# A change to a kernel

A Trainium2 kernel in raw Bass. Each change is traced through the code before it is run; then its result is given, and at the end why.

## The inputs

From the reference program:

~~~python
D_MODEL = 1024
BATCH = 1
SEQ = 512
DEPTH = 1
C_CONV = 512
CONV_WIDTH = 31
RW_HEADS = 8
RW_HEAD_DIM = 64
RW_WIDTH = RW_HEADS * RW_HEAD_DIM
LORA_W = 32
LORA_A = 32
LORA_G = 96
N_BRANCH = 2
PK_HEADS = 8
PK_DIM = 256
PK_HALF = PK_DIM // 2
N_KEYS = 128
N_EXPERTS = N_KEYS * N_KEYS
PK_TOPK = 16
EXPERT_BLOCK = 128
NORM_EPS = 1e-6
LN_EPS = 1e-5
GN_EPS = 64e-5
COL_CONV = 2 * C_CONV
COL_RKV = 3 * RW_WIDTH
COL_LORA = LORA_W + LORA_A + LORA_G
COL_GATE = N_BRANCH * D_MODEL
D_IN = COL_CONV + COL_RKV + COL_LORA + COL_GATE
kernel_name = 'hybrid_conv_rwkv7_peer_block'
_drawn_inputs = setup_inputs
def setup_inputs(seed: int = 0) -> dict:
    key = jax.random.key(seed)
    ks = jax.random.split(key, 40)
    f32 = jnp.float32
    L = DEPTH
    def nrm(k, shape, std):
        return jax.random.normal(k, shape, f32) * std
    def ones_noise(k, shape, base=1.0):
        return base + 0.05 * jax.random.normal(k, shape, f32)
    return {
        'x': jax.random.normal(ks[0], (BATCH, SEQ, D_MODEL), f32),
        'norm_mix_g': ones_noise(ks[1], (L, D_MODEL)),
        'w_in': nrm(ks[2], (L, D_MODEL, D_IN), D_MODEL ** -0.5),
        'conv_dw': nrm(ks[3], (L, CONV_WIDTH, C_CONV), CONV_WIDTH ** -0.5),
        'conv_dw_b': nrm(ks[4], (L, C_CONV), 0.02),
        'conv_ln_g': ones_noise(ks[5], (L, C_CONV)),
        'conv_ln_b': nrm(ks[6], (L, C_CONV), 0.02),
        'conv_pw': nrm(ks[7], (L, C_CONV, D_MODEL), C_CONV ** -0.5),
        'conv_pw_b': nrm(ks[8], (L, D_MODEL), 0.02),
        'rw_mu': jax.random.uniform(ks[9], (L, COL_RKV + COL_LORA), f32),
        'rw_w0': jax.random.uniform(ks[10], (L, RW_WIDTH), f32, -5.0, -1.0),
        'rw_w2': nrm(ks[11], (L, LORA_W, RW_WIDTH), 0.3 * LORA_W ** -0.5),
        'rw_a0': nrm(ks[12], (L, RW_WIDTH), 0.1),
        'rw_a2': nrm(ks[13], (L, LORA_A, RW_WIDTH), LORA_A ** -0.5),
        'rw_g2': nrm(ks[14], (L, LORA_G, RW_WIDTH), LORA_G ** -0.5),
        'rw_k_k': ones_noise(ks[15], (L, RW_WIDTH), 0.85),
        'rw_k_a': ones_noise(ks[16], (L, RW_WIDTH)),
        'rw_r_k': nrm(ks[17], (L, RW_HEADS, RW_HEAD_DIM), 0.1),
        'rw_gn_g': ones_noise(ks[18], (L, RW_WIDTH)),
        'rw_gn_b': nrm(ks[19], (L, RW_WIDTH), 0.02),
        'rw_w_o': nrm(ks[20], (L, RW_WIDTH, D_MODEL), RW_WIDTH ** -0.5),
        'w_out': nrm(ks[21], (L, D_MODEL, D_MODEL), D_MODEL ** -0.5),
        'norm_ffn_g': ones_noise(ks[22], (L, D_MODEL)),
        'peer_wq': nrm(ks[23], (L, D_MODEL, PK_HEADS * PK_DIM), D_MODEL ** -0.5),
        'peer_keys': nrm(ks[24], (L, PK_HEADS, 2, N_KEYS, PK_HALF), PK_HALF ** -0.5),
        'peer_u': nrm(ks[25], (L, N_EXPERTS, D_MODEL), D_MODEL ** -0.5),
        'peer_v': nrm(ks[26], (L, N_EXPERTS, D_MODEL), 0.25),
        'norm_f_g': ones_noise(ks[27], (D_MODEL,)),
    }
def setup_inputs(seed=0):
    import zlib
    import numpy as np
    out = dict(_drawn_inputs(seed))
    spreads = {}
    factors = {'conv_dw_b': 3.136,
     'conv_ln_b': 4.842,
     'conv_pw_b': 3.677,
     'rw_w2': 5.589,
     'rw_a0': 3.529,
     'rw_k_k': 12.095,
     'rw_gn_g': 3.119,
     'rw_gn_b': 15.329,
     'conv_ln_g': 3.101,
     'norm_ffn_g': 3.207}
    for name, (base, spread) in spreads.items():
        noise = np.random.default_rng([zlib.crc32(name.encode()), seed]).standard_normal(out[name].shape)
        drawn = base * np.exp(spread * noise) if base else spread * noise
        out[name] = __import__('jax').numpy.asarray(drawn.astype(out[name].dtype))
    for name, factor in factors.items():
        out[name] = (out[name] * factor).astype(out[name].dtype)
    return out
~~~

## The kernel

This version passes the check below. Parts that the changes do not touch are left out, as marked.

~~~python
from contextlib import ExitStack
import numpy as np
import concourse.bass as bass
from concourse import mybir
F32 = mybir.dt.float32
F32R = mybir.dt.float32r
U32 = mybir.dt.uint32
ALU = mybir.AluOpType
ACT = mybir.ActivationFunctionType
AX = mybir.AxisListType
P = 128
D, T = 1024, 512
DC = D // P
CB = 512 // P
TAPS = 31
HEADS, HD = 8, 64
CHUNK = 64
TT = T // P
# ... lines 19 to 27 stand in the diff
VOFF = {}
_o = 0
for _n, _c in VEC:
    VOFF[_n] = _o
    _o += _c
NVEC = _o
W_RKV, W_CONV, W_MIX, W_OUT, W_Q = 0, 12, 20, 44, 52
NW = 68
WRAW, WSPL = 4, 2
MIX_ORDER = [("a", 0), ("b", 0), ("a", 1), ("b", 1)]
for _d in range(DC):
    MIX_ORDER += [("p", _d)] + ([("a", _d + 2), ("b", _d + 2)] if _d + 2 < DC else [])
G = 4
# ... lines 41 to 46 left out
def build(nc, xT, consts, reset, vecs, wlora, wall, w2a2, g2, keysT, uT, v_tab, w_dram, g_dram, yT):
    def at(name, kb, shape, dt=F32):
        return nc.alloc_sbuf_tensor_at(name, shape, dt, offset=16512 + int(kb * KB))
    cst = at("cst", 0, [P, NCONST, P])
# ... lines 51 to 80 left out
    kh = at("kh", 101, [P, 2, CB, P])
    rt = at("rt", 105, [P, 2, CB, P])
    be = at("be", 109, [P, 2, CB, P])
    ke = at("ke", 113, [P, 2, CB, P])
    ld = at("ld", 117, [P, CB, P])
    ep = at("ep", 119, [P, CB, P])
    em = at("em", 121, [P, CB, P])
    ex = at("ex", 123, [P, CB, P])
    aa = at("aa", 125, [P, CB, P])
    kn = at("kn", 127, [P, CB, P])
    k2 = at("k2", 129, [P, CB, P])
    bb = at("bb", 131, [P, CB, P])
    sqh = at("sqh", 133, [P, CB, P])
# ... lines 94 to 106 stand in the diff
    state = at("state", 203, [P, CB, P])
    sdec = at("sdec", 205, [P, CB, P])
    yt = r_in
    bonus = k_in
    cyH = at("cyH", 125, [P, CB, T], F32R)
    cyL = at("cyL", 133, [P, CB, T], F32R)
    oH = at("oH", 157, [P, CB, T], F32R)
    oL = at("oL", 165, [P, CB, T], F32R)
    mixH = at("mixH", 173, [P, DC, T], F32R)
    mixL = at("mixL", 44, [P, DC, T], F32R)
    sga = at("sga", 60, [P, 2, T])
    sgw = at("sgw", 64, [P, 2, T])
    ma = at("ma", 68, [P, T])
# ... lines 120 to 149 left out
    uH = at("uH", 28, [P, 2, DC, P], F32R)
    uL = at("uL", 36, [P, 2, DC, P], F32R)
    vraw = at("vraw", 44, [P, 2, G, 512])
    vH = at("vH", 60, [P, 4, 512], F32R)
    vL = at("vL", 68, [P, 4, 512], F32R)
    ge = at("ge", 84, [P, 2, T])
    af = at("af", 157, [P, 2, T])
    gl = at("gl", 161, [P, 2, PRE, T])
    wg = at("wg", 169, [P, 2, NTB, G, T_W])
    aH = at("aH", 125, [P, 2 * G, T], F32R)
    aL = at("aL", 141, [P, 2 * G, T], F32R)
    yo = at("yo", 12, [P, 2, T])
    sq3 = at("sq3", 16, [P, 2, T])
# ... lines 163 to 168 stand in the diff
    def bc1(a, n):
        return a.unsqueeze(2).broadcast_to([P, a.shape[1], n, a.shape[2]])
    def bc2(a, n):
        return a.unsqueeze(3).broadcast_to([P, a.shape[1], a.shape[2], n])
    def bc(col, n):
        return col.unsqueeze(2).broadcast_to([P, col.shape[1], n])
    with ExitStack() as ctx:
        def sem(name):
            return ctx.enter_context(nc.semaphore(name))
        bank = [ctx.enter_context(nc.psum_tensor(f"bank{i}", [P, 512], F32)) for i in range(8)]
        filled = [sem(f"bank{i}_filled") for i in range(8)]
        taken = [sem(f"bank{i}_taken") for i in range(8)]
        turn = {}
# ... lines 182 to 219 left out
        def wait_filled(eng, name):
            eng.wait_ge(filled[turn[name][0]], turn[name][1])
        def wait_taken(eng, name):
            eng.wait_ge(taken[turn[name][0]], turn[name][2])
        def fill_sem(name):
            return filled[turn[name][0]]
        def take_sem(name):
            return taken[turn[name][0]]
        def ps(name):
            return bank[turn[name][0]]
        @block.tensor
        def _(pe):
            def begin(name, b):
                if takes[b]:
                    pe.wait_ge(taken[b], takes[b])
                fills[b] += 1
                takes[b] += 1
                turn[name] = (b, fills[b], takes[b])
                return bank[b]
            def mm(out, lhsT, rhs, start=True, stop=True):
                return pe.matmul(out, lhsT, rhs, start=start, stop=stop, skip_group_check=True)
            def mm3(out, lH, lL, rH, rL, first, last):
                mm(out, lH, rH, first, False)
                mm(out, lH, rL, False, False)
                return mm(out, lL, rH, False, last)
            def project(name, b, n, xH, xL):
                o = begin(name, b)
# ... lines 247 to 250 left out
                last.then_inc(fill_sem(name), 1)
            def mean_square(name, b, sqt, nth):
                o = begin(name, b)
                fills[b] -= 1
                for c in range(DC):
                    pe.wait_ge(sq_ready, nth * DC + c + 1)
                    mm(o[:, :], C(C_M1024), sqt[:, c % 2, :], c == 0, c == DC - 1).then_inc(sq_used, 1)
# ... lines 258 to 261 left out
            for name, b, lo, n in (("lora_a", 1, 0, LW + LA), ("lora_b", 2, LW + LA, LG)):
                o = begin(name, b)
# ... lines 264 to 266 left out
                last.then_inc(fill_sem(name), 1)
            for n in range(W_MIX):
                project(f"w{n}", (3, 1)[n % 2], n, hH, hL)
            def conv_stats():
                o = begin("cmean", 2)
                for i in range(CB):
                    pe.wait_ge(conv_out, i + 1)
                    last = mm(o[:, :], C(C_M512), cy[:, i, :], i == 0, i == CB - 1)
# ... lines 275 to 278 left out
                o = begin("cvar", 2)
                for i in range(CB):
                    pe.wait_ge(cy_sq, i + 1)
                    last = mm(o[:, :], C(C_M512), glu[:, i, 0:T], i == 0, i == CB - 1)
# ... lines 283 to 286 left out
            def tile_bank():
                ring[0] += 1
                return ring[0] % 5
            def low_rank(t):
                ts_ = slice(t * P, (t + 1) * P)
                for name, r0, r1 in (("zw", 0, LW), ("za", LW, LW + LA)):
                    o = begin(f"{name}{t}", tile_bank())
                    for i in range(CB):
                        last = mm(o[:, i * P:(i + 1) * P], w2a2_s[r0:r1, i * P:(i + 1) * P], lwa[r0:r1, ts_])
                    last.then_inc(fill_sem(f"{name}{t}"), 1)
            def head_sum(name, s, t):
                o = begin(f"{name}{t}", tile_bank())
                pe.wait_ge(s, t + 1)
                mm(o[:, :], C(C_HEAD1), sqh[:, :, :].rearrange("p a b -> p (a b)")).then_inc(
                    fill_sem(f"{name}{t}"), 1)
            def token_major(t):
                pe.wait_ge(feats_ready, t + 1)
                for name, src in (("nkt", nkt[:, t % 2]), ("v", v_in[:, :, t * P:(t + 1) * P]),
                                  ("be", be[:, t % 2]), ("ke", ke[:, t % 2])):
                    o = begin(f"{name}T{t}", tile_bank())
# ... lines 307 to 312 stand in the diff
                for name, l, r in (("M", "n", "b"), ("MT", "b", "n"), ("ak", "k", "n"), ("rb", "b", "r"),
                                   ("rq", "k", "r")):
                    for par in range(2):
# ... lines 316 to 322 stand in the diff
                    for par in range(2):
# ... lines 324 to 372 stand in the diff
                else:
                    pe.wait_ge(state_ready, 1)
                for i in range(CB):
                    last = mm(o[rows, i * P:(i + 1) * P], w1t[:, t % 2, i, rows], state[:, i, :], False, i == CB - 1)
                last.then_inc(fill_sem(f"SA{c}"), 1)
                st = begin(f"ST{c}", 6)
                wait_taken(pe, f"keT{t}")
                for i in range(CB):
                    q = slice(i * P, (i + 1) * P)
                    mm(st[:, q], ke_tok[rows, t % 2, q], v_tok[rows, t % 2, q], i == 0, False)
                y = begin(f"Y{c}", 7)
                for i in range(CB):
                    mm(y[:, i * CHUNK:(i + 1) * CHUNK], state[:, i, :], rt[:, t % 2, i, rows], i == 0, False)
                wait_taken(pe, f"beT{t}")
                wait_taken(pe, f"SA{c}")
                for i in range(CB):
                    q = slice(i * P, (i + 1) * P)
                    last = mm(st[:, q], be_tok[rows, t % 2, q], sa[rows, q], False, i == CB - 1)
                last.then_inc(fill_sem(f"ST{c}"), 1)
                for par in range(2):
                    wait_taken(pe, f"rb{par}_{t}")
                    wait_taken(pe, f"rq{par}_{t}")
# ... lines 395 to 402 stand in the diff
            head_sum("rk", rk_ready, 0)
            token_major(0)
            for t in range(TT):
                more = t + 1 < TT
                products(t)
                invert(t)
                if more:
                    low_rank(t + 1)
                solved(t)
                if more:
                    head_sum("kn", sqk_ready, t + 1)
                chunk(2 * t)
                if more:
# ... lines 416 to 419 left out
            def mix_block(k):
# ... lines 421 to 426 left out
                for name, b, c0, xH, xL in ((f"pw{d}", 5, 0, cyH, cyL), (f"wo{d}", 6, CB, oH, oL)):
                    o = begin(name, b)
# ... lines 429 to 431 left out
                    last.then_inc(fill_sem(name), 1)
            conv_stats()
            wait_taken(pe, f"Y{2 * TT - 1}")
            for i in range(CB):
                o = begin(f"gmean{i}", 0)
                mm(o[:, :], C(C_HEADM), yt[:, i, :]).then_inc(filled[0], 1)
                if i in (1, 3):
                    mix_block(2 + i // 2)
                o = begin(f"gvar{i}", 1)
                pe.wait_ge(ysq_ready, i + 1)
                mm(o[:, :], C(C_HEADM), gsq[:, :]).then_inc(filled[1], 1)
                o = begin(f"gate{i}", 2)
                mm(o[:, :], g2_s[:, i * P:(i + 1) * P], lgs[:, :]).then_inc(filled[2], 1)
# ... lines 445 to 454 left out
            def key_scores(m):
                o = begin(f"sc{m}", 1 + m % 2)
                wait_taken(pe, f"q{m}")
                for t in range(TT):
                    last = mm(o[:, t * P:(t + 1) * P], qt[:, m % 2, t * P:(t + 1) * P], keys[:, m, :])
                last.then_inc(fill_sem(f"sc{m}"), 1)
# ... lines 461 to 480 left out
            for t in range(TT):
                for j, (name, src) in enumerate((("e1", ee[:, t, 0, :]), ("e2", ee[:, t, 1, :]),
                                                 ("gt", best[:, t].rearrange("p a b -> p (a b)")))):
                    o = begin(f"{name}T{t}", j)
                    pe.transpose(o[:, 0:P], src, C(C_ID)).then_inc(fill_sem(f"{name}T{t}"), 1)
# ... lines 486 to 488 left out
            with pe.Fori(0, NPRE // 8) as i:
                for j in range(4):
                    for b in range(4):
# ... lines 492 to 496 left out
                        for k in range(4):
                            last = mm(o[:, k * P:(k + 1) * P], oh2[:, b, k, :], rh[:, b, k, :])
# ... lines 499 to 529 left out
        def _(sp):
            sp.dma_start(xin[:, :, :], xT).then_inc(s_x, 16)
            sp.dma_start(cst[:, :, :], consts).then_inc(s_cst, 16)
# ... lines 533 to 558 left out
            def store_g(n, s):
                sp.wait_ge(gelu_ready, n + 3)
                dst = g_dram[n] if isinstance(n, int) else g_dram[bass.ds(n, 1)].rearrange("n p t -> p (n t)")
                sp.dma_start(dst, ge[:, s, :]).then_inc(g_stored[s], 16)
# ... lines 563 to 613 left out
        def _(act):
            def fn(out, in_, f, **kw):
                return act.activation(out, in_, f, **kw)
            def root(out, name, k):
                return fn(out, ps(name)[:, :], ACT.Sqrt, bias=vc("eps", k))
# ... lines 619 to 625 left out
            def split_h(n):
# ... lines 627 to 631 left out
                fn(wH[:, n % WSPL, :, :], wraw[:, n % WRAW, :, :], ACT.Copy).then_inc(wh_ready, 1)
            act.wait_ge(s_x, 16)
            for c in range(DC):
                if c >= 2:
                    act.wait_ge(sq_used, c - 1)
                fn(sq[:, c % 2, :], xin[:, c, :], ACT.Square).then_inc(sq_ready, 1)
            act.wait_ge(sq_used, DC)
            act.wait_ge(s_cst, 48)
            root(rs[:, :], "ms1", 0).then_inc(take_sem("ms1"), 1)
            act.wait_ge(s_lora, 16)
            fn(wloH[:, :, :], wlo[:, :, :], ACT.Copy).then_inc(wloh_ready, 1)
# ... lines 643 to 646 left out
            for name, n in (("lora_a", LW + LA), ("lora_b", LG)):
                wait_filled(act, name)
                fn(shift[0:n, slot, 1:], ps(name)[0:n, :], ACT.Copy).then_inc(take_sem(name), 1)
                slot += 1
            act.wait_ge(lora_shifted, 1)
            fn(lwa[0:LW, :], sgb[0:LW, :], ACT.Tanh).then_inc(lora_ready, 1)
            act.wait_ge(lora_shifted, 2)
            fn(lgs[:, :], sgb[0:LG, :], ACT.Sigmoid).then_inc(lora_ready, 1)
            for n in range(12):
# ... lines 656 to 660 left out
                fn(shift[:, n % 2, 1:], ps(f"w{n}")[:, :], ACT.Copy).then_inc(take_sem(f"w{n}"), 1)
                split_h(n + 2)
            for i in range(CB):
# ... lines 664 to 667 left out
                fn(sgb[:, :], ps(f"w{n}")[:, :], ACT.Sigmoid).then_inc(take_sem(f"w{n}"), 1)
# ... lines 669 to 671 left out
            def conv_squares():
                for i in range(CB):
# ... lines 674 to 677 left out
                    fn(glu[:, i, 0:T], cy[:, i, :], ACT.Square).then_inc(cy_sq, 1)
            def decay_and_a(t):
                for name, dst, col in (("zw", ld, "w0"), ("za", aa, "a0")):
# ... lines 681 to 683 left out
                    for i in range(CB):
                        last = fn(dst[:, i, :], ps(f"{name}{t}")[:, i * P:(i + 1) * P], ACT.Sigmoid,
                                  bias=vc(col, i))
                    last.then_inc(take_sem(f"{name}{t}"), 1)
            def kk_squares(t):
# ... lines 689 to 691 left out
                fn(sqh[:, :, :], kn[:, :, :], ACT.Square).then_inc(sqk_ready, 1)
            def root_and_exps(t):
                wait_taken(act, f"kn{t}")
                fn(be[:, t % 2], be[:, t % 2], ACT.Sqrt).then_inc(kn_root, 1)
                act.wait_ge(cum_ready, t + 1)
                fn(em[:, :, :], bb[:, :, :], ACT.Exp, scale=-1.0)
                fn(ep[:, :, :], bb[:, :, :], ACT.Exp)
                fn(ex[:, :, :], ex[:, :, :], ACT.Exp).then_inc(exps_ready, 1)
            def token_copies(t):
                for name, dst in (("nkt", nkt_tok), ("v", v_tok), ("be", be_tok), ("ke", ke_tok)):
                    wait_filled(act, f"{name}T{t}")
                    if t >= 2:
                        wait_filled(act, f"Y{2 * t - 3}")
                    fn(dst[:, t % 2, :], ps(f"{name}T{t}")[:, :], ACT.Copy).then_inc(take_sem(f"{name}T{t}"), 1)
            def chunk_copies(c):
                rows = slice(CHUNK * (c % 2), CHUNK * (c % 2) + CHUNK)
                wait_filled(act, f"SA{c}")
                if c:
                    wait_filled(act, f"Y{c - 1}")
                fn(sa[rows, :], ps(f"SA{c}")[rows, :], ACT.Copy).then_inc(take_sem(f"SA{c}"), 1)
                wait_filled(act, f"Y{c}")
                fn(yt[:, :, c * CHUNK:(c + 1) * CHUNK],
                   ps(f"Y{c}")[:, 0:CB * CHUNK].rearrange("p (a b) -> p a b", b=CHUNK), ACT.Copy).then_inc(
                       take_sem(f"Y{c}"), 1)
            decay_and_a(0)
            kk_squares(0)
            root_and_exps(0)
            token_copies(0)
            for t in range(TT):
# ... lines 721 to 731 stand in the diff
                    kk_squares(t + 1)
                chunk_copies(2 * t)
                if more:
                    root_and_exps(t + 1)
                chunk_copies(2 * t + 1)
                if more:
                    token_copies(t + 1)
            split_h(W_MIX)
            split_h(W_MIX + 1)
            for c in range(DC):
                fn(hH[:, c, :], h[:, c, :], ACT.Copy).then_inc(h_again, 1)
            conv_squares()
            def gate(k):
# ... lines 745 to 749 left out
                fn((sga if kind == "a" else sgw)[:, d % 2, :], ps(name)[:, :], ACT.Sigmoid).then_inc(
                    take_sem(name), 1)
# ... lines 752 to 755 left out
            root(rs[:, :], "cvar", 1).then_inc(take_sem("cvar"), 1)
            for i in range(CB):
                wait_taken(act, f"gmean{i}")
                fn(gsq[:, :], yt[:, i, :], ACT.Square).then_inc(ysq_ready, 1)
# ... lines 760 to 764 left out
                root(ma[:, :], f"gvar{i}", 2).then_inc(take_sem(f"gvar{i}"), 1)
            for i in range(CB):
                act.wait_ge(cy_norm, CB - 1 + i + 1)
                fn(glu[:, i, 0:T], cy[:, i, :], ACT.Sigmoid).then_inc(cy_sig, 1)
# ... lines 769 to 777 left out
            for c in range(DC):
# ... lines 779 to 781 left out
                fn(sq2[:, c % 2, :], x1[:, c, :], ACT.Square).then_inc(sq_ready, 1)
            act.wait_ge(sq_used, 2 * DC)
            root(rs2[:, :], "ms2", 0).then_inc(take_sem("ms2"), 1)
            for m in range(2 * PKH):
# ... lines 786 to 788 left out
                fn(qt[:, m % 2, :], ps(f"q{m}")[:, :], ACT.Copy).then_inc(take_sem(f"q{m}"), 1)
                split_h(W_Q + m + 2)
            def u_high(n, lap, slot):
# ... lines 792 to 794 left out
                fn(uH[:, slot % 2, :, :], uraw[:, slot, :, :], ACT.Copy).then_inc(uh_ready, 1)
            def gelu(n, s):
                act.wait_ge(scores_done, n + 1)
                fn(ge[:, s, :], bank[4 + s][:, :], ACT.Gelu).then_inc(gelu_ready, 1)
# ... lines 799 to 815 left out
            fn(best[:, :, :, :], best[:, :, :, :], ACT.Exp).then_inc(best_exp, 1)
            for t in range(TT):
                for j, name in enumerate(("e1", "e2", "gt")):
                    wait_filled(act, f"{name}T{t}")
                    fn(et[:, j, t * P:(t + 1) * P], ps(f"{name}T{t}")[:, 0:P], ACT.Copy).then_inc(
                        take_sem(f"{name}T{t}"), 1)
            act.sem_inc(wst_ready, 2)
            def w_batches(i, j):
                for b in range(4):
                    act.wait_ge(wmm_done, 4 + 16 * i + 4 * j + b + 1)
                    o = 4 * (4 * (j % 2) + b)
                    fn(wst[:, j // 2, :, o:o + 4].rearrange("p e t -> p t e"),
                       bank[6 + b % 2][:, :].rearrange("p (t e) -> p t e", t=4), ACT.Copy).then_inc(wst_ready, 1)
# ... lines 829 to 840 left out
            def a_high(q, par, g):
                act.wait_ge(act_ready, G * q + g + 1)
                fn(aH[:, par * G + g, :], af[:, g % 2, :], ACT.Copy).then_inc(ah_ready, 1)
            def v_high(q, u):
# ... lines 845 to 851 left out
                fn(vH[:, u % 4, :], vraw[:, u // G, u % G, :], ACT.Copy).then_inc(vh_ready, 1)
# ... lines 853 to 885 left out
            for c in range(DC):
# ... lines 887 to 889 left out
                fn(sq3[:, c % 2, :], x1[:, c, :], ACT.Square).then_inc(sq_ready, 1)
            act.wait_ge(sq_used, 3 * DC)
            root(rs3[:, :], "ms3", 0).then_inc(take_sem("ms3"), 1)
        @block.vector
        def _(dve):
            count = [0]
            def tick(ins):
                count[0] += 1
                ins.then_inc(dve_order, 1)
# ... lines 899 to 910 left out
            tick(tsc(omka[:, :], vc("ka", 0, CB), -1.0, 1.0, ALU.mult, ALU.add))
# ... lines 912 to 928 left out
            stt(sgb[0:64, :], sdiff[0:64, :], vc("mua", 0, 1, 64), shift[0:64, 0, 1:], ALU.mult, ALU.add).then_inc(
# ... lines 930 to 936 left out
            stt(sgb[0:LG, :], sdiff[0:LG, :], vc("mub", 0, 1, LG), shift[0:LG, 1, 1:], ALU.mult, ALU.add).then_inc(
                lora_shifted, 1)
            for n in range(12):
                dst = (r_in, k_in, v_in)[n // 4]
# ... lines 941 to 943 left out
                stt(dst[:, n % 4, :], sdiff[:, :], vc("mu", n), shift[:, n % 2, 1:], ALU.mult, ALU.add).then_inc(
# ... lines 945 to 948 left out
            for i in range(CB):
# ... lines 950 to 952 left out
                tt(glu[:, i, TAPS - 1:], ps(f"w{n + 1}")[:, :], sgb[:, :], ALU.mult).then_inc(take_sem(f"w{n + 1}"), 1)
# ... lines 954 to 958 left out
            def taps(k):
                for _ in range(k):
                    if done_taps[0] == CB * TAPS:
                        return
                    i, j = divmod(done_taps[0], TAPS)
                    done_taps[0] += 1
                    if j == 0:
                        ins = tsc(cy[:, i, :], glu[:, i, 0:T], vc("dw", i * TAPS), vc("dwb", i), ALU.mult, ALU.add)
                    else:
                        dve.wait_ge(dve_order, last_tap[0])
                        ins = stt(cy[:, i, :], glu[:, i, j:j + T], vc("dw", i * TAPS + j), cy[:, i, :],
                                  ALU.mult, ALU.add)
                    if j < TAPS - 1:
                        tick(ins)
                        last_tap[0] = count[0]
                    else:
                        ins.then_inc(conv_out, 1)
# ... lines 976 to 985 stand in the diff
                tick(tsc(flat(ld[:, :, :]), flat(ld[:, :, :]), -float(np.exp(-0.5)), None, ALU.mult))
                after()
                if t >= 2:
                    wait_filled(dve, f"Y{2 * t - 3}")
                tick(dve.tensor_tensor_scan(flat(bb[:, :, :]), rst[:, :], flat(ld[:, :, :]), 0.0, ALU.mult, ALU.add))
                after()
                tt(flat(ex[:, :, :]), flat(bb[:, :, :]), flat(ld[:, :, :]), ALU.subtract).then_inc(cum_ready, 1)
                tt(kn[:, :, :], k_in[:, :, tsl], bc(vc("kk", 0, CB), P), ALU.mult).then_inc(kn_ready, 1)
                wait_taken(dve, f"za{t}")
                for i in range(CB):
                    ins = tsc(k2[:, i, :], aa[:, i, :], vc("ka", i), omka[:, i:i + 1], ALU.mult, ALU.add)
                tick(ins)
                after()
                tick(tt(k2[:, :, :], k_in[:, :, tsl], k2[:, :, :], ALU.mult))
                wait_filled(dve, f"kn{t}")
                tsc(flat(be[:, s]), ps(f"kn{t}")[:, :], 1e-24, None, ALU.max).then_inc(take_sem(f"kn{t}"), 1)
                after()
            def keys_and_rates(t):
                tsl, s = slice(t * P, (t + 1) * P), t % 2
# ... lines 1005 to 1017 left out
            def scaled(t):
                tsl, s = slice(t * P, (t + 1) * P), t % 2
                tick(tt(kh[:, s], k2[:, :, :], em[:, :, :], ALU.mult))
                tick(dve.tensor_copy(pend[:, s], ep[:, :, CHUNK - 1::CHUNK]))
                after()
                tick(tt(bh[:, s], bb[:, :, :], em[:, :, :], ALU.mult))
                wait_filled(dve, f"rk{t}")
                tt(bonus[:, :, tsl], ps(f"rk{t}")[:, :].rearrange("p (a b) -> p a b", b=P), v_in[:, :, tsl],
                   ALU.mult).then_inc(take_sem(f"rk{t}"), 1)
                after()
                for src, dst in ((bh, be), (kh, ke)):
                    for i in range(CB):
                        pe_ = pend[:, s, i, :].unsqueeze(2).broadcast_to([P, 2, CHUNK])
                        ins = tt(dst[:, s, i, :].rearrange("p (c n) -> p c n", n=CHUNK),
                                 src[:, s, i, :].rearrange("p (c n) -> p c n", n=CHUNK), pe_, ALU.mult)
# ... lines 1033 to 1064 stand in the diff
                            if name not in turn:
# ... lines 1066 to 1072 stand in the diff
                s = (c // 2) % 2
                if c:
                    wait_taken(dve, f"ST{c - 1}")
                else:
                    dve.wait_ge(state_ready, 1)
                tick(tt(sdec[:, :, :], state[:, :, :], bc(pend[:, s, :, c % 2], P), ALU.mult))
                after()
                wait_filled(dve, f"ST{c}")
                wait_filled(dve, f"SA{c}")
                wait_filled(dve, f"Y{c}")
                for par in range(2):
                    rows = slice(HD * par, HD * par + HD)
                    ins = tt(state[rows, :, rows],
                             ps(f"ST{c}")[rows, :].rearrange("p (a b) -> p a b", b=P)[:, :, rows],
                             sdec[rows, :, rows], ALU.add)
                ins.then_inc(take_sem(f"ST{c}"), 1)
# ... lines 1089 to 1109 left out
            for i in range(CB):
                tt(cy[:, i, :], cy[:, i, :], ps("cmean")[:, :], ALU.subtract).then_inc(
                    cy_norm if i < CB - 1 else take_sem("cmean"), 1)
# ... lines 1113 to 1118 left out
            for i in range(CB):
                tick(tt(cy[:, i, :], cy[:, i, :], rs[:, :], ALU.mult))
                after()
                tsc(cy[:, i, :], cy[:, i, :], vc("lng", i), vc("lnb", i), ALU.mult, ALU.add).then_inc(cy_norm, 1)
            for i in range(CB):
                wait_filled(dve, f"gmean{i}")
                tt(yt[:, i, :], yt[:, i, :], ps(f"gmean{i}")[:, :], ALU.subtract).then_inc(take_sem(f"gmean{i}"), 1)
# ... lines 1126 to 1132 left out
                tick(tsc(yt[:, i, :], yt[:, i, :], vc("gng", i), vc("gnb", i), ALU.mult, ALU.add))
                after()
                tick(tt(yt[:, i, :], yt[:, i, :], bonus[:, i, :], ALU.add))
                after()
                wait_filled(dve, f"gate{i}")
                tt(yt[:, i, :], yt[:, i, :], ps(f"gate{i}")[:, :], ALU.mult).then_inc(take_sem(f"gate{i}"), 1)
# ... lines 1139 to 1150 left out
            for k in range(4, len(MIX_ORDER)):
# ... lines 1152 to 1157 left out
                stt(ma[:, :], ps(f"pw{d}")[:, :], vc("pwb", d), sga[:, d % 2, :], ALU.add, ALU.mult).then_inc(
                    take_sem(f"pw{d}"), 1)
                wait_taken(dve, f"gb{d}")
                wait_filled(dve, f"wo{d}")
                tt(mb[:, :], ps(f"wo{d}")[:, :], sgw[:, d % 2, :], ALU.mult).then_inc(take_sem(f"wo{d}"), 1)
                wait_taken(dve, f"pw{d}")
                wait_taken(dve, f"wo{d}")
                tick(tt(mm_[:, :], ma[:, :], mb[:, :], ALU.add))
# ... lines 1166 to 1171 left out
            for d in range(DC):
                dve.wait_ge(xr_loaded, 16)
                wait_filled(dve, f"wout{d}")
                tt(x1[:, d, :], ps(f"wout{d}")[:, :], x1[:, d, :], ALU.add).then_inc(take_sem(f"wout{d}"), 1)
# ... lines 1176 to 1185 left out
            for m in range(2 * PKH):
# ... lines 1187 to 1189 left out
                S = [ps(f"sc{m}")[:, t * P:(t + 1) * P] for t in range(TT)]
# ... lines 1191 to 1200 left out
                ins.then_inc(take_sem(f"sc{m}"), 1)
# ... lines 1202 to 1208 left out
            iota16 = C(C_IOTA)[:, 0:TOPK]
            for t in range(TT):
                tick(tt(cand[:, :, :, :], bc2(tv[:, t, 0], TOPK), bc1(tv[:, t, 1], TOPK), ALU.add))
# ... lines 1212 to 1230 left out
                for j in range(2):
                    tick(tt(oneh[:, :, :], bc(cf[:, j, :], TOPK),
                            iota16.unsqueeze(1).broadcast_to([P, PKH * TOPK, TOPK]), ALU.is_equal))
# ... lines 1234 to 1237 left out
                    tick(dve.tensor_reduce(ee[:, t, j, :], oneh[:, :, :], AX.X, ALU.add))
                    after()
            hk = "p a b c -> p (a b) c"
            rows = best[:, :, :, :].rearrange(hk)
# ... lines 1242 to 1244 left out
            tt(rows, rows, bc(flat_sum, TOPK), ALU.subtract).then_inc(best_sub, 1)
            dve.wait_ge(best_exp, 1)
            tick(dve.tensor_reduce(flat_sum, rows, AX.X, ALU.add))
# ... lines 1248 to 1250 left out
            tt(rows, rows, bc(flat_sum, TOPK), ALU.mult).then_inc(ee_ready, 1)
# ... lines 1252 to 1259 left out
            with dve.Fori(0, NPRE // 8) as i:
                for j in range(4):
                    for b in range(4):
                        dve.wait_ge(wmm_done, 16 * i + 4 * j + b + 1)
                        for k in range(4):
                            tok = bass.ds(2 * T_W * i + 16 * j + 4 * b + k, 1)
                            ins = tsc(rh[:, b, k, :], C(C_IOTA), et[:, 0, tok], et[:, 2, tok],
                                      ALU.is_equal, ALU.mult)
                        tsc(oh2[:, b, 3, :], C(C_IOTA), et[:, 1, tok], None, ALU.is_equal).then_inc(rh_ready, 1)
# ... lines 1269 to 1286 left out
            def add_up(q, sweep):
                for j in range(4):
                    dve.wait_ge(sweep_done, 8 * q + 4 * sweep + j + 1)
                    dst = x1[:, 4 * sweep + j, :]
                    tt(dst, bank[j][:, :], dst, ALU.add).then_inc(acc_added, 1)
# ... lines 1292 to 1340 left out
        def _(pool):
# ... lines 1342 to 1355 left out
            with pool.Fori(0, NPRE // 8) as i:
                pool.tensor_copy(e2s[:, :], et[:, 1, bass.ds(2 * T_W * i, 2 * T_W)]).then_inc(pool_order, 1)
                pool.wait_ge(pool_order, i + 1)
                for j in range(4):
                    for b in range(4):
                        pool.wait_ge(wmm_done, 16 * i + 4 * j + b + 1)
                        pool.sem_inc(batch_begun, 1)
                        for k in range(3):
                            tok = 16 * j + 4 * b + k
                            ins = pool.tensor_scalar(oh2[:, b, k, :], C(C_IOTA), e2s[:, tok:tok + 1], None,
                                                     ALU.is_equal)
                        ins.then_inc(oh2_ready, 1)
                pool.wait_ge(oh2_ready, 16 * i + 16)
def constants():
    i, j = np.arange(P)[:, None], np.arange(P)[None, :]
    c = np.zeros((NCONST, P, P), np.float32)
    c[C_ID] = i == j
# ... lines 1373 to 1384 stand in the diff
    return np.asarray(v).reshape(-1, P).T
def kernel(x, norm_mix_g, w_in, conv_dw, conv_dw_b, conv_ln_g, conv_ln_b, conv_pw, conv_pw_b,
           rw_mu, rw_w0, rw_w2, rw_a0, rw_a2, rw_g2, rw_k_k, rw_k_a, rw_r_k, rw_gn_g, rw_gn_b,
           rw_w_o, w_out, norm_ffn_g, peer_wq, peer_keys, peer_u, peer_v, norm_f_g):
    import concourse.bacc as bacc
    from concourse.bass_utils import run_bass_kernel_spmd
    def pad(v):
        return np.pad(np.asarray(v), (0, P - len(v)))[:, None]
    def blocks(w):
        w = np.asarray(w)
        return w.reshape(w.shape[0] // P, P, w.shape[1] // P, P).transpose(2, 1, 0, 3)
    w = np.asarray(w_in)[0]
    r0 = 2 * 512
# ... lines 1398 to 1404 left out
    for kind, d in MIX_ORDER:
        order += [(ga if kind == "a" else gb)[d][None] if kind != "p" else np.concatenate([pw[d], wo[d]], 1)[None]]
    order += [blocks(w_out[0]), blocks(peer_wq[0])]
    mu = np.asarray(rw_mu)[0]
    dw = np.asarray(conv_dw)[0].reshape(TAPS, CB, P).transpose(2, 1, 0).reshape(P, CB * TAPS)
    cols = {"gmix": columns(norm_mix_g[0]), "dw": dw, "dwb": columns(conv_dw_b[0]), "lng": columns(conv_ln_g[0]),
            "lnb": columns(conv_ln_b[0]), "pwb": columns(conv_pw_b[0]), "mu": columns(mu[:1536]),
            "mua": pad(mu[1536:1600]), "mub": pad(mu[1600:1696]), "w0": columns(rw_w0[0]), "a0": columns(rw_a0[0]),
            "kk": columns(rw_k_k[0]), "ka": columns(rw_k_a[0]), "rk": columns(np.asarray(rw_r_k)[0].reshape(-1)),
            "gng": columns(rw_gn_g[0]), "gnb": columns(rw_gn_b[0]), "gffn": columns(norm_ffn_g[0]),
            "gf": columns(norm_f_g), "eps": np.full((P, 3), (NORM_EPS, LN_EPS, GN_EPS), np.float32)}
    consts, reset = constants()
    arrays = {
        "xT": np.asarray(x)[0].T.reshape(DC, P, T).transpose(1, 0, 2),
        "consts": consts,
        "reset": reset,
        "vecs": np.concatenate([cols[n] for n, _ in VEC], 1),
        "wlora": w[:, lo0:ga0].reshape(DC, P, LW + LA + LG).transpose(1, 0, 2),
        "wall": np.concatenate(order, 0),
        "w2a2": np.concatenate([np.asarray(rw_w2)[0], np.asarray(rw_a2)[0]], 0),
        "g2": np.asarray(rw_g2)[0],
        "keysT": np.asarray(peer_keys)[0].reshape(2 * PKH, NK, P).transpose(2, 0, 1),
        "uT": np.asarray(peer_u)[0].reshape(NK, NK, DC, P).transpose(0, 3, 2, 1),
        "v_tab": np.asarray(peer_v)[0],
# ... lines 1429 to 1431 left out
    for name, a in arrays.items():
        arrays[name] = a = np.ascontiguousarray(a)
        args[name] = nc.dram_tensor(name, a.shape, mybir.dt.from_np(a.dtype), kind="ExternalInput").ap()
    args["w_dram"] = nc.dram_tensor("w_dram", (NTB, P, NK, T_W), F32, kind="Internal").ap()
    args["g_dram"] = nc.dram_tensor("g_dram", (NPRE, P, T), F32, kind="Internal").ap()
# ... lines 1437 to 1440 left out
~~~

## The check

Each version is built for the chip and then run in the instruction-level simulator with its race detector on. The run must end, and the outputs must be finite and agree with the reference within bounds. A version can fail by a data race, a semaphore race, a deadlock, NaN or inf, wrong values, a read of memory that it has not written, or a refusal by the build. The simulator fills memory that was never written with NaN and refuses most reads of bytes that still belong to an earlier tile.

## Change 1, to the kernel above

~~~diff
--- before.py
+++ after.py
@@ -19,9 +19,9 @@
 LW, LA, LG = 32, 32, 96
 PKH, TOPK, NK = 8, 16, 128
 NORM_EPS, LN_EPS, GN_EPS = 1e-6, 1e-5, 64e-5
-C_ID, C_M1024, C_M512, C_HEAD1, C_HEADM, C_STRICT, C_INCL, C_E1, C_E1T, C_E2, C_E4, C_E8, C_E16, C_E32, \
-    C_IOTA = range(15)
-NCONST = 15
+C_ID, C_M1024, C_M512, C_HEAD1, C_HEADM, C_IOTA = range(6)
+K_ID, K_STRICT, K_INCL, K_E1, K_E1T, K_E2, K_E4, K_E8, K_E16, K_E32 = range(10)
+NCONST = 6 + 5
 VEC = [("gmix", DC), ("dw", CB * TAPS), ("dwb", CB), ("lng", CB), ("lnb", CB), ("pwb", DC), ("mu", 12),
        ("mua", 1), ("mub", 1), ("w0", CB), ("a0", CB), ("kk", CB), ("ka", CB), ("rk", CB), ("gng", CB),
        ("gnb", CB), ("gffn", DC), ("gf", DC), ("eps", 3)]
@@ -94,13 +94,13 @@
     pend = at("pend", 202, [P, 2, CB, 2])
     tok = [at(n, 135 + 4 * i, [P, 2, CB * P]) for i, n in enumerate(["v_tok", "be_tok", "ke_tok", "nkt_tok"])]
     v_tok, be_tok, ke_tok, nkt_tok = tok
-    lt = at("lt", 151, [P, 2, 4, P])
-    nn = at("nn", 155, [P, 2, 4, P])
-    xx = at("xx", 159, [P, 2, 4, P])
-    mak = at("mak", 163, [P, 2, 4, P])
-    nt = at("nt", 167, [P, 2, 2, 4, P])
-    mrb = at("mrb", 175, [P, 2, 2, 4, P])
-    mrk = at("mrk", 183, [P, 2, 2, 4, P])
+    lt = at("lt", 151, [P, 2, CB, CHUNK])
+    nn = at("nn", 153, [P, 2, CB, CHUNK])
+    xx = at("xx", 155, [P, 2, CB, CHUNK])
+    mak = at("mak", 157, [P, 2, CB, CHUNK])
+    nt = at("nt", 159, [P, 2, 2, CB, CHUNK])
+    mrb = at("mrb", 163, [P, 2, 2, CB, CHUNK])
+    mrk = at("mrk", 167, [P, 2, 2, CB, CHUNK])
     w1t = at("w1t", 191, [P, 2, CB, P])
     mv = at("mv", 195, [P, 2, 512])
     sa = at("sa", 199, [P, 512])
@@ -163,6 +163,9 @@
     rs3 = at("rs3", 20, [P, T])
     def C(i):
         return cst[:, i, :]
+    def K(i):
+        m = cst[:, 6 + i // 2, CHUNK * (i % 2):CHUNK * (i % 2 + 1)]
+        return m.unsqueeze(1).broadcast_to([P, CB, CHUNK])
     def vc(name, i=0, n=1, rows=P):
         o = VOFF[name] + i
         return vec[0:rows, o:o + n]
@@ -307,6 +310,12 @@
                     for i in range(CB):
                         last = pe.transpose(o[:, i * P:(i + 1) * P], src[:, i, :], C(C_ID))
                     last.then_inc(fill_sem(f"{name}T{t}"), 1)
+            CHUNKS = (slice(0, CHUNK), slice(CHUNK, P))
+            def blocks_product(o, par, left, right):
+                for i in range(CB):
+                    for c in CHUNKS:
+                        last = mm(o[c, i * CHUNK:(i + 1) * CHUNK], left[c, par, i, :], right[c, par, i, :])
+                return last
             def products(t):
                 pe.wait_ge(feats_ready, t + 1)
                 f = {"n": nkt, "b": bh, "k": kh, "r": rt}
@@ -316,7 +325,9 @@
                         rows = slice(HD * par, HD * par + HD)
                         o = begin(f"{name}{par}_{t}", tile_bank())
                         for i in range(CB):
-                            last = mm(o[:, i * P:(i + 1) * P], f[l][rows, t % 2, i, :], f[r][rows, t % 2, i, :])
+                            for c in CHUNKS:
+                                last = mm(o[c, i * CHUNK:(i + 1) * CHUNK], f[l][rows, t % 2, i, c],
+                                          f[r][rows, t % 2, i, c])
                         last.then_inc(fill_sem(f"{name}{par}_{t}"), 1)
             def invert(t):
                 for lv in range(5):
@@ -324,49 +335,46 @@
                         o = begin(f"X{lv}{par}_{t}", tile_bank())
                         wait_taken(pe, f"MT{par}_{t}")
                         wait_taken(pe, f"M{par}_{t}" if lv == 0 else f"N{lv - 1}{par}_{t}")
-                        for i in range(4):
-                            last = mm(o[:, i * P:(i + 1) * P], lt[:, par, i, :], nn[:, par, i, :])
-                        last.then_inc(fill_sem(f"X{lv}{par}_{t}"), 1)
+                        blocks_product(o, par, lt, nn).then_inc(fill_sem(f"X{lv}{par}_{t}"), 1)
                     for par in range(2):
                         wait_taken(pe, f"X{lv}{par}_{t}")
                         if lv:
                             wait_taken(pe, f"NT{lv - 1}{par}_{t}")
                         if lv < 4:
                             o = begin(f"N{lv}{par}_{t}", tile_bank())
-                            for i in range(4):
-                                last = mm(o[:, i * P:(i + 1) * P], nt[:, t % 2, par, i, :], xx[:, par, i, :])
-                            last.then_inc(fill_sem(f"N{lv}{par}_{t}"), 1)
+                            blocks_product(o, par, nt[:, t % 2], xx).then_inc(fill_sem(f"N{lv}{par}_{t}"), 1)
                         o = begin(f"NT{lv}{par}_{t}", tile_bank())
-                        for i in range(4):
-                            last = mm(o[:, i * P:(i + 1) * P], xx[:, par, i, :], nt[:, t % 2, par, i, :])
-                        last.then_inc(fill_sem(f"NT{lv}{par}_{t}"), 1)
+                        blocks_product(o, par, xx, nt[:, t % 2]).then_inc(fill_sem(f"NT{lv}{par}_{t}"), 1)
             def solved(t):
-                o = begin(f"W1{t}", tile_bank())
                 wait_taken(pe, f"nktT{t}")
-                for par in range(2):
-                    wait_taken(pe, f"NT4{par}_{t}")
-                    for i in range(CB):
-                        c = (2 * i + par) * HD
-                        last = mm(o[HD * par:HD * par + HD, i * P:(i + 1) * P], nkt_tok[:, t % 2, c:c + HD],
-                                  nt[:, t % 2, par, i, :])
-                last.then_inc(fill_sem(f"W1{t}"), 1)
+                wait_taken(pe, f"NT40_{t}")
+                wait_taken(pe, f"NT41_{t}")
+                for k, c in enumerate(CHUNKS):
+                    o = begin(f"W1{2 * t + k}", tile_bank())
+                    for par in range(2):
+                        for i in range(CB):
+                            q = slice((2 * i + par) * HD, (2 * i + par + 1) * HD)
+                            last = mm(o[HD * par:HD * par + HD, i * CHUNK:(i + 1) * CHUNK],
+                                      nkt_tok[c, t % 2, q], nt[c, t % 2, par, i, :])
+                    last.then_inc(fill_sem(f"W1{2 * t + k}"), 1)
                 o = begin(f"MV{t}", tile_bank())
                 wait_taken(pe, f"vT{t}")
                 for par in range(2):
                     wait_taken(pe, f"ak{par}_{t}")
                     for i in range(CB):
-                        c = (2 * i + par) * HD
-                        last = mm(o[:, c:c + HD], mak[:, par, i, :], v_tok[:, t % 2, c:c + HD])
+                        q = slice((2 * i + par) * HD, (2 * i + par + 1) * HD)
+                        for c in CHUNKS:
+                            last = mm(o[c, q], mak[c, par, i, :], v_tok[c, t % 2, q])
                 last.then_inc(fill_sem(f"MV{t}"), 1)
             def chunk(c):
                 t, rows = c // 2, slice(CHUNK * (c % 2), CHUNK * (c % 2) + CHUNK)
                 o = begin(f"SA{c}", 5)
                 wait_taken(pe, f"MV{t}")
-                wait_taken(pe, f"W1{t}")
+                wait_taken(pe, f"W1{c}")
                 for par in range(2):
                     for i in range(CB):
                         q = (2 * i + par) * HD
-                        mm(o[rows, q:q + HD], nt[:, t % 2, par, i, rows], mv[:, t % 2, q:q + HD],
+                        mm(o[rows, q:q + HD], nt[rows, t % 2, par, i, :], mv[rows, t % 2, q:q + HD],
                            par == 0 and i == 0, False)
                 if c:
                     wait_taken(pe, f"ST{c - 1}")
@@ -395,8 +403,8 @@
                     for i in range(CB):
                         q = slice((2 * i + par) * HD, (2 * i + par + 1) * HD)
                         yo_ = y[HD * par:HD * par + HD, i * CHUNK:(i + 1) * CHUNK]
-                        mm(yo_, v_tok[rows, t % 2, q], mrk[rows, t % 2, par, i, rows], False, False)
-                        last = mm(yo_, sa[rows, q], mrb[rows, t % 2, par, i, rows], False, True)
+                        mm(yo_, v_tok[rows, t % 2, q], mrk[rows, t % 2, par, i, :], False, False)
+                        last = mm(yo_, sa[rows, q], mrb[rows, t % 2, par, i, :], False, True)
                 last.then_inc(fill_sem(f"Y{c}"), 1)
             low_rank(0)
             head_sum("kn", sqk_ready, 0)
@@ -721,11 +729,13 @@
                 more = t + 1 < TT
                 if more:
                     decay_and_a(t + 1)
-                wait_filled(act, f"W1{t}")
-                if t >= 2:
-                    wait_filled(act, f"Y{2 * t - 3}")
-                fn(w1t[:, t % 2, :, :], ps(f"W1{t}")[:, :].rearrange("p (a b) -> p a b", b=P), ACT.Copy).then_inc(
-                    take_sem(f"W1{t}"), 1)
+                for c in (2 * t, 2 * t + 1):
+                    wait_filled(act, f"W1{c}")
+                    if t >= 2:
+                        wait_filled(act, f"Y{2 * t - 3}")
+                    fn(w1t[:, t % 2, :, CHUNK * (c % 2):CHUNK * (c % 2 + 1)],
+                       ps(f"W1{c}")[:, 0:CB * CHUNK].rearrange("p (a b) -> p a b", b=CHUNK), ACT.Copy).then_inc(
+                        take_sem(f"W1{c}"), 1)
                 wait_filled(act, f"MV{t}")
                 fn(mv[:, t % 2, :], ps(f"MV{t}")[:, :], ACT.Copy).then_inc(take_sem(f"MV{t}"), 1)
                 if more:
@@ -976,10 +986,11 @@
             dve.memset(state[:, :, :], 0.0).then_inc(state_ready, 1)
             def flat(a):
                 return a.rearrange("p a b -> p (a b)")
+            def heads(name):
+                return ps(name)[:, 0:CB * CHUNK].rearrange("p (a b) -> p a b", b=CHUNK)
             def masked(name, dst, mask, par):
                 wait_filled(dve, name)
-                m = C(mask).unsqueeze(1).broadcast_to([P, 4, P])
-                tt(dst, ps(name)[:, :].rearrange("p (a b) -> p a b", b=P), m, ALU.mult).then_inc(take_sem(name), 1)
+                tt(dst, heads(name), K(mask), ALU.mult).then_inc(take_sem(name), 1)
             def decays(t):
                 tsl, s = slice(t * P, (t + 1) * P), t % 2
                 wait_taken(dve, f"zw{t}")
@@ -1033,32 +1044,29 @@
                 ins.then_inc(feats_ready, 1)
             def masks_and_inverse(t):
                 s = t % 2
-                ident4 = C(C_ID).unsqueeze(1).broadcast_to([P, 4, P])
                 for par in range(2):
                     name = f"M{par}_{t}"
                     wait_filled(dve, name)
-                    tick(tt(xx[:, par], ps(name)[:, :].rearrange("p (a b) -> p a b", b=P),
-                            C(C_E1).unsqueeze(1).broadcast_to([P, 4, P]), ALU.mult))
+                    tick(tt(xx[:, par], heads(name), K(K_E1), ALU.mult))
                     after()
-                    tt(nn[:, par], xx[:, par], ident4, ALU.add).then_inc(take_sem(name), 1)
+                    tt(nn[:, par], xx[:, par], K(K_ID), ALU.add).then_inc(take_sem(name), 1)
                     taps(1)
                 for par in range(2):
                     name = f"MT{par}_{t}"
                     wait_filled(dve, name)
-                    tick(tt(lt[:, par], ps(name)[:, :].rearrange("p (a b) -> p a b", b=P),
-                            C(C_STRICT).unsqueeze(1).broadcast_to([P, 4, P]), ALU.mult))
+                    tick(tt(lt[:, par], heads(name), K(K_STRICT), ALU.mult))
                     after()
-                    tick(tt(nt[:, s, par], lt[:, par], C(C_E1T).unsqueeze(1).broadcast_to([P, 4, P]), ALU.mult))
+                    tick(tt(nt[:, s, par], lt[:, par], K(K_E1T), ALU.mult))
                     after()
-                    tt(nt[:, s, par], nt[:, s, par], ident4, ALU.add).then_inc(take_sem(name), 1)
+                    tt(nt[:, s, par], nt[:, s, par], K(K_ID), ALU.add).then_inc(take_sem(name), 1)
                     taps(1)
-                for name, dst, mask in (("ak", mak, C_STRICT), ("rb", mrb, C_INCL), ("rq", mrk, C_INCL)):
+                for name, dst, mask in (("ak", mak, K_STRICT), ("rb", mrb, K_INCL), ("rq", mrk, K_INCL)):
                     for par in range(2):
                         masked(f"{name}{par}_{t}", dst[:, par] if dst is mak else dst[:, s, par], mask, par)
                         taps(1)
                 for lv in range(5):
                     for par in range(2):
-                        masked(f"X{lv}{par}_{t}", xx[:, par], (C_E2, C_E4, C_E8, C_E16, C_E32)[lv], par)
+                        masked(f"X{lv}{par}_{t}", xx[:, par], (K_E2, K_E4, K_E8, K_E16, K_E32)[lv], par)
                         taps(1)
                     for par in range(2):
                         for name, dst in ((f"N{lv}{par}_{t}", nn[:, par]), (f"NT{lv}{par}_{t}", nt[:, s, par])):
@@ -1066,7 +1074,7 @@
                                 continue
                             wait_filled(dve, name)
                             wait_filled(dve, f"NT{lv}{par}_{t}")
-                            tt(dst, ps(name)[:, :].rearrange("p (a b) -> p a b", b=P), dst, ALU.add).then_inc(
+                            tt(dst, heads(name), dst, ALU.add).then_inc(
                                 take_sem(name), 1)
                         taps(1)
             def new_state(c):
@@ -1373,12 +1381,14 @@
     c[C_M1024], c[C_M512] = 1.0 / D, 1.0 / 512
     c[C_HEAD1] = i // HD == j // HD
     c[C_HEADM] = c[C_HEAD1] / HD
-    same = i // CHUNK == j // CHUNK
-    c[C_STRICT], c[C_INCL] = same & (i < j), same & (i <= j)
-    for k, b in ((C_E1, 1), (C_E2, 2), (C_E4, 4), (C_E8, 8), (C_E16, 16), (C_E32, 32)):
-        c[k] = (i // (2 * b) == j // (2 * b)) & (i % (2 * b) >= b) & (j % (2 * b) < b)
-    c[C_E1T] = c[C_E1].T
     c[C_IOTA] = j + 0 * i
+    i, j = np.arange(P)[:, None] % CHUNK, np.arange(CHUNK)[None, :]
+    masks = {K_ID: i == j, K_STRICT: i < j, K_INCL: i <= j}
+    for k, b in ((K_E1, 1), (K_E2, 2), (K_E4, 4), (K_E8, 8), (K_E16, 16), (K_E32, 32)):
+        masks[k] = (i // (2 * b) == j // (2 * b)) & (i % (2 * b) >= b) & (j % (2 * b) < b)
+    masks[K_E1T] = (i // 2 == j // 2) & (j % 2 == 1) & (i % 2 == 0)
+    for k, m in masks.items():
+        c[6 + k // 2, :, CHUNK * (k % 2):CHUNK * (k % 2 + 1)] = m
     reset = np.broadcast_to((np.arange(T) % CHUNK != 0).astype(np.float32), (P, T))
     return np.ascontiguousarray(c.transpose(1, 0, 2)), np.ascontiguousarray(reset)
 def columns(v):
~~~

### Trace

1. The hunks, in order.
- Constants: `NCONST` falls from 15 to 11; ten masks become `K_*`, two per `cst` slot.
- `lt`, `nn`, `xx`, `mak`, `nt`, `mrb`, `mrk`: last dim 128 to 64, new offsets 151 to 167.
- `K(i)`: a 64-column half of `cst[:, 6 + i // 2]`, broadcast over `CB`.
- `CHUNKS`, `blocks_product`: two matmuls per `i`, at partitions 0-63 and 64-127.
- `products`, `invert`: outputs in `o[c, i*64:(i+1)*64]`.
- `solved`: `W1` becomes two turns per `t`, each with a ring bank; `MV` is split by chunk.
- `chunk`: waits on `W1{c}`; contraction over `rows` only; `mrk`, `mrb` indexed `:`.
- ScalarE: two `w1t` copies per `t`.
- VectorE: `heads`, `masked`, `masks_and_inverse` read 256 columns and use `K`.
- `constants`: masks built on `i % CHUNK`.

2. SBUF. `[P, 2, 4, 64]` fp32 is 2048 bytes: `lt` 151-153, `nn` 153-155, `xx` 155-157, `mak` 157-159. `[P, 2, 2, 4, 64]` is 4096 bytes: `nt` 159-163, `mrb` 163-167, `mrk` 167-171. They are disjoint, start where `nkt_tok` ends (135 + 16 = 151) and end before `w1t` at 191. Do later tenants overlap a tile that lives longer? `oH` (157-165) and `oL` (165-173) now cover `mrb` and `mrk`, last read in `Y7`. They derive from `yt` after `gmean`, which follows `wait_taken(pe, f"Y{2 * TT - 1}")`; their writing lines are left out. `cyH` and `cyL` span 125-141, below the moved tiles.

3. Constants. `K_E32` = 9 gives slot 10, columns 64-128, inside 11 slots. `K(i)` and `c[6 + k // 2, :, CHUNK * (k % 2):...]` use the same index. `C_IOTA` is set before `i, j` are rebound. With `i % CHUNK`, partition 64+r carries the row of partition r, which is the second diagonal block. For b = 32, `i // 64 == j // 64` holds everywhere in a block, leaving i ≥ 32, j < 32. The old `C_E1.T` is true for the same pair with j odd, i even: `masks[K_E1T]` matches. All ten masks are assigned, and `s_cst` still gets one `consts` DMA, so the count 48 stands.

4. Values. Every old mask was zero off the two diagonal 64×64 blocks, so only those blocks mattered. `products`: `f[l][rows, s, i, c]` is [64 channels, 64 tokens], the output sits on partitions `c`, columns i·64: i = 0 gives 0-64, i = 3 gives 192-256, all that `heads` reads. `blocks_product` computes left_c.T @ right_c. `W1{c}`: `nkt_tok[c, s, q].T @ nt[c, ...]` gives [head dim, chunk tokens], and both `par` fill 128 partitions × 256 columns; the copy lands in `w1t[:, s, :, 64k:64k+64]`, which `w1t[:, t % 2, i, rows]` reads. `MV`: q covers 0-512, c covers all partitions. No unwritten PSUM column is read.

5. Written-bits. The new matmuls in `products`, `invert` and `solved` have `start=True` and nothing accumulates onto them. The Trainium skill, "PSUM — Partial Sum Buffer", states that the first-matmul flag clears bits and not data, so neighbours keep their values. `SA{c}` keeps one start, at par 0, i 0; the other seven find clear bits, and the `w1t` matmuls add.

6. Semaphores. The ring advances one more per `t`; `begin` waits `taken[b] >= takes[b]` for any bank. Is there a cycle? PE order: `zw`, `za` of t+1, `W1{2t}`, `W1{2t+1}`, `MV`, `kn`, five or six turns over five banks. ScalarE takes them in that order: `decay_and_a`, two `w1t` copies, `mv`. `W1{2t}` reuses the bank five turns back, among the level-4 turns `X41`, `NT40`, `NT41`: the sequence is X40, X41, NT40, NT41, zw, za, W1a, so W1a takes X41's bank, W1b NT40's, MV NT41's, `kn` zw's. All are taken earlier by VectorE or ScalarE without needing these turns. Names: `W10` to `W17` differ from the lower-case `w{n}`. `chunk(2t+1)` waits `W1{2t+1}`; a later turn on that bank begins only after that take. The overwrite of `w1t` slot s is still behind `Y{2t-3}`.

7. Row tiles. The same page states that two TensorE writes from different row tiles of one tiling mode into one bank × quadrant collide. A matmul's row tile is the start partition of its operands, its column tile that of its output (the Trainium skill, "TensorE: Matmul & The Clock Gate").
- `products`: row fixed by `par`, one bank per `par`; columns 0 and 64 differ. One row tile per bank.
- `W1{c}`: row is `c`, one bank per chunk. One row tile per bank.
- `blocks_product`, `MV`: tiles (0,0) and (64,64) alternate in one bank with no wait. Row 0 writes only `o[0:64]`, quadrants 0-1; row 64 only `o[64:128]`, quadrants 2-3. The PSUM page treats different quadrants of a bank as accessible together, but its vendor quote on row tiles names the bank alone. The bytes and quadrants are disjoint; a coarser detector would object here.

8. `SA{c}`, `ST{c}` and `Y{c}`, for odd c. `SA1`: first part has operands at partition 64 with K = 64, output `o[64:128]`. Then `w1t[:, ...]` with `state`, K = 128 from partition 0, adds onto the same bytes. Before the change both parts were K = 128 from row 0; now start rows differ. Between them stands only `wait_taken(pe, f"ST{c - 1}")`, a VectorE increment unrelated to the first part of `SA1`. Is this a collision? The K = 128 matmul spans all rows, including 64-127, so it needs the sub-arrays that the K = 64 matmul uses; the tensor page reports overlap where row groups differ and matmuls that start and end in program order. The measured collision is for row tiles of one tiling mode, and these are two modes. `Y{c}` has the reverse pair, K = 128 then K = 64 at row 64, though separated by `wait_taken(pe, f"SA{c}")`. `ST1` uses row 64 throughout. The Trainium skill does not say how mixed sizes collide.

9. Across turns in bank 5: `SA1` (row 64) begins after `taken[5]` for `SA0`, which follows its fill. In `solved`, moving both `NT4` waits ahead of the loop removes none. VectorE's two-SBUF-input operands (`xx`, `K`) both start at partition 0, and each `tt` has at most one PSUM input.

10. Weighing. Space, masks, shapes, written-bits and waits close. Open to a degree are step 7 (two row tiles in one bank, different quadrants) and step 8 (overlapping rows). The riskiest new access is `blocks_product`; `o[c, i * CHUNK:(i + 1) * CHUNK]` closes it by tying each row tile to its own quadrants, while `W1`, where two row tiles would share quadrants, gets `begin(f"W1{2 * t + k}", tile_bank())`. The forecast is a pass, with a bank conflict as the likeliest failure otherwise.

Verdict before the run: it passes the check (chance of passing: 62 in 100).

### Result

The version passed the check.

## Why change 1 passed

A near version failed with a data race:

~~~text
PsumBankConflict: PSUM bank conflict (core 0): PE WRITE(bank4) and the earlier PE WRITE(bank4) both use PSUM bank 4, partitions 0-31, and nothing orders them: the earlier instruction is PE instruction #875 and engine PE is only synchronized with PE instructions through #858. PSUM collision: two Tensor Engine matmuls from different row tiles (stationary operands at SBUF partitions 0 and 64, tiling mode 64x64) write the same PSUM bank quadrant (partitions 0-63 and 0-63) without ordering. The PE array runs different row tiles of one tiling mode concurrently; on trn2 this is NRT error 1004 (PSUM_COLLISION) at 4 or more fp32 columns per matmul and silently wrong sums at 1-2 columns.
[cut]
~~~

From that version to this one:

~~~diff
--- before.py
+++ after.py
@@ -347,14 +347,15 @@
                         blocks_product(o, par, xx, nt[:, t % 2]).then_inc(fill_sem(f"NT{lv}{par}_{t}"), 1)
             def solved(t):
-                o = begin(f"W1{t}", tile_bank())
                 wait_taken(pe, f"nktT{t}")
-                for par in range(2):
-                    wait_taken(pe, f"NT4{par}_{t}")
-                    for i in range(CB):
-                        q = slice((2 * i + par) * HD, (2 * i + par + 1) * HD)
-                        for c in CHUNKS:
-                            last = mm(o[HD * par:HD * par + HD, i * P + c.start:i * P + c.stop],
+                wait_taken(pe, f"NT40_{t}")
+                wait_taken(pe, f"NT41_{t}")
+                for k, c in enumerate(CHUNKS):
+                    o = begin(f"W1{2 * t + k}", tile_bank())
+                    for par in range(2):
+                        for i in range(CB):
+                            q = slice((2 * i + par) * HD, (2 * i + par + 1) * HD)
+                            last = mm(o[HD * par:HD * par + HD, i * CHUNK:(i + 1) * CHUNK],
                                       nkt_tok[c, t % 2, q], nt[c, t % 2, par, i, :])
-                last.then_inc(fill_sem(f"W1{t}"), 1)
+                    last.then_inc(fill_sem(f"W1{2 * t + k}"), 1)
                 o = begin(f"MV{t}", tile_bank())
                 wait_taken(pe, f"vT{t}")
@@ -370,5 +371,5 @@
                 o = begin(f"SA{c}", 5)
                 wait_taken(pe, f"MV{t}")
-                wait_taken(pe, f"W1{t}")
+                wait_taken(pe, f"W1{c}")
                 for par in range(2):
                     for i in range(CB):
@@ -729,9 +730,11 @@
                 if more:
                     decay_and_a(t + 1)
-                wait_filled(act, f"W1{t}")
-                if t >= 2:
-                    wait_filled(act, f"Y{2 * t - 3}")
-                fn(w1t[:, t % 2, :, :], ps(f"W1{t}")[:, :].rearrange("p (a b) -> p a b", b=P), ACT.Copy).then_inc(
-                    take_sem(f"W1{t}"), 1)
+                for c in (2 * t, 2 * t + 1):
+                    wait_filled(act, f"W1{c}")
+                    if t >= 2:
+                        wait_filled(act, f"Y{2 * t - 3}")
+                    fn(w1t[:, t % 2, :, CHUNK * (c % 2):CHUNK * (c % 2 + 1)],
+                       ps(f"W1{c}")[:, 0:CB * CHUNK].rearrange("p (a b) -> p a b", b=CHUNK), ACT.Copy).then_inc(
+                        take_sem(f"W1{c}"), 1)
                 wait_filled(act, f"MV{t}")
                 fn(mv[:, t % 2, :], ps(f"MV{t}")[:, :], ACT.Copy).then_inc(take_sem(f"MV{t}"), 1)
~~~

The change halves the contraction to 64 tokens, so matmuls that once spanned all 128 rows now sit on two row tiles, partitions 0 and 64. The rule comes from the Trainium skill, "PSUM — Partial Sum Buffer", and the message repeats it: two row tiles of one tiling mode must not write one bank quadrant unordered.

`W1` is the exposed place. Its operands `nkt_tok[c, t % 2, q]` and `nt[c, t % 2, par, i, :]` take their row tile from `c`, while the output `o[HD * par:HD * par + HD, ...]` takes its partitions from `par`. The near version ran `for c in CHUNKS` innermost under one `begin(f"W1{t}", tile_bank())`. For `par` 0, rows 0 and 64 both wrote partitions 0-63 back to back, likely the pair in the message ("partitions 0 and 64, tiling mode 64x64", "partitions 0-63 and 0-63"). Disjoint columns gave no protection.

`o = begin(f"W1{2 * t + k}", tile_bank())` gives each chunk the next ring bank. The original kernel was safe because `nkt_tok[:, t % 2, c:c + HD]` contracted over all partitions, one row tile. `blocks_product` and `MV` share a bank across row tiles but write `o[c, ...]`, separate quadrants. The page's vendor quote forbids sharing the bank at all; the message counts by quadrant. On the chip: not run.

The trace in hindsight. The forecast was right. Step 7 decided it: "`W1{c}`: row is `c`, one bank per chunk", and step 10 named the `begin` line that separates the near version. Step 10 ranked `blocks_product` riskiest; the run shows `W1` was where a conflict arose.

Step 6 is false in "five or six turns over five banks": `zw`, `za`, two `W1`, `MV`, `kn` are six turns, and three at t = 3. Its bank mapping holds where `more` is true. Step 8 is wrong to count `wait_taken(pe, f"SA{c}")` as separating the pair in `Y{c}`: `SA{c}` is filled before the first matmul of `Y{c}` is issued, so its take orders none of them; that pair stood in the kernel before the change too.

The pass settles, for the simulator, the doubts of step 7 (separate quadrants of one bank) and step 8 (K = 64 then K = 128 in `SA1`). Step 2 rested on left-out lines for `oH` and `oL`, step 3 on them for the count 48.

To carry over. When a change splits a matmul's contraction into slices that start at different partitions, list for each PSUM bank the operands' start partition against the output partitions. Two row tiles of one tiling mode that write the same quadrant need separate banks, or a wait or an explicit drain between them, even with disjoint columns.
